# A change to a kernel

A Trainium2 kernel in Tile for eight cores. Each change is traced through the code before it is run; then its result is given, and at the end why.

## The inputs

From the reference program:

~~~python
D_MODEL = 1024
BATCH = 1
SEQ = 512
DEPTH = 2
HEAD_DIM = 64
SWA_HEADS = 6
SWA_KV_HEADS = 2
SWA_GROUP = SWA_HEADS // SWA_KV_HEADS
SWA_WINDOW = 128
DIL_WINDOWS = (128, 512, 2048)
DIL_RATES = (1, 4, 16)
DIL_GROUPS = 3
DIL_HEADS_PER_GROUP = 2
DIL_HEADS = DIL_GROUPS * DIL_HEADS_PER_GROUP
MEM_HEADS = 4
MEM_LEN = 256
N_BUCKETS = 32
MAX_DISTANCE = 2048
SELF_HEADS = SWA_HEADS + DIL_HEADS
FFN_DIM = 2816
BLOCK = 128
N_BRANCH = 3
N_SANDWICH = 6
EPS = 1e-6
A_Q = SWA_HEADS * HEAD_DIM
A_KV = SWA_KV_HEADS * HEAD_DIM
B_W = DIL_HEADS * HEAD_DIM
C_W = MEM_HEADS * HEAD_DIM
P_IN = A_Q + 2 * A_KV + 3 * B_W + C_W
kernel_name = "hybrid_swa_dilated_memory_macaron_block"
_drawn_inputs = setup_float32
def setup_float32(seed: int = 0) -> dict:
    key = jax.random.key(0)
    ks = jax.random.split(key, 20)
    f32 = jnp.float32
    def nrm(k, shape, fan_in):
        return jax.random.normal(k, shape, f32) * (fan_in ** -0.5)
    return {
        "x": jax.random.normal(ks[0], (BATCH, SEQ, D_MODEL), f32),
        "mem": jax.random.normal(ks[1], (BATCH, MEM_LEN, D_MODEL), f32),
        "rel_bias": 0.5 * jax.random.normal(ks[2], (N_BUCKETS, SELF_HEADS), f32),
        "norm_gain": 1.0 + 0.05 * jax.random.normal(ks[3], (DEPTH, N_SANDWICH, D_MODEL), f32),
        "mem_norm_gain": 1.0 + 0.05 * jax.random.normal(ks[4], (DEPTH, D_MODEL), f32),
        "w_ffn1_in": nrm(ks[5], (DEPTH, D_MODEL, 2 * FFN_DIM), D_MODEL),
        "w_ffn1_out": nrm(ks[6], (DEPTH, FFN_DIM, D_MODEL), FFN_DIM),
        "w_in": nrm(ks[7], (DEPTH, D_MODEL, P_IN), D_MODEL),
        "sinks": 0.5 * jax.random.normal(ks[8], (DEPTH, SWA_HEADS), f32),
        "w_mem_kv": nrm(ks[9], (DEPTH, D_MODEL, 2 * C_W), D_MODEL),
        "w_gate": nrm(ks[10], (DEPTH, D_MODEL, N_BRANCH * D_MODEL), D_MODEL),
        "b_gate": 0.01 * jax.random.normal(ks[11], (DEPTH, N_BRANCH, D_MODEL), f32),
        "w_br_a": nrm(ks[12], (DEPTH, A_Q, D_MODEL), A_Q),
        "w_br_b": nrm(ks[13], (DEPTH, B_W, D_MODEL), B_W),
        "w_br_c": nrm(ks[14], (DEPTH, C_W, D_MODEL), C_W),
        "w_o": nrm(ks[15], (DEPTH, D_MODEL, D_MODEL), D_MODEL),
        "w_ffn2_in": nrm(ks[16], (DEPTH, D_MODEL, 2 * FFN_DIM), D_MODEL),
        "w_ffn2_out": nrm(ks[17], (DEPTH, FFN_DIM, D_MODEL), FFN_DIM),
    }
def setup_float32(seed=0):
    import zlib
    import numpy as np
    out = dict(_drawn_inputs(seed))
    spreads = {}
    factors = {'sinks': 5.46, 'b_gate': 8.0}
    for name, (base, spread) in spreads.items():
        noise = np.random.default_rng([zlib.crc32(name.encode()), seed]).standard_normal(out[name].shape)
        drawn = base * np.exp(spread * noise) if base else spread * noise
        out[name] = __import__('jax').numpy.asarray(drawn.astype(out[name].dtype))
    for name, factor in factors.items():
        out[name] = (out[name] * factor).astype(out[name].dtype)
    return out
def setup_inputs():
    return {k: jnp.asarray(v).astype(jnp.bfloat16) for k, v in setup_float32(0).items()}
~~~

## The kernel

This version passes the check below. Parts that the changes do not touch are left out, as marked.

~~~python
import numpy as np
from contextlib import ExitStack
from concourse import mybir, bass
BF = mybir.dt.bfloat16
F32 = mybir.dt.float32
ALU = mybir.AluOpType
ACT = mybir.ActivationFunctionType
AX = mybir.AxisListType
EPS = 1e-6
NEG = -1e30
RG = [list(range(8))]
H = 352
MT = [(0, 128), (128, 128), (256, 96)]
DEPTH = 2
TOP, LEN = 511, 1024
def input_shard_spec():
    A = ("core_a", "core_b", "hbm")
    return {
        "w_ffn1_out": (None, A, None),
        "w_ffn2_out": (None, A, None),
        "w_gate": (None, None, A),
        "w_mem_kv": ("core_a", None, ("core_b", "hbm")),
        "mem_norm_gain": ("core_a", None),
    }
def _take(g, n):
    for _ in range(n):
        if next(g, 1) is not None:
            return
        yield
def _bucket(dist):
    max_exact = 16
    d = np.maximum(dist, 1).astype(np.float32)
    large = max_exact + (np.log(d / np.float32(max_exact)) / np.float32(np.log(2048 / max_exact))
                         * np.float32(16)).astype(np.int32)
    large = np.minimum(large, 31)
    return np.where(dist < max_exact, dist, large)
def _onehot(valid):
    oh = np.zeros((33, LEN), np.float32)
    for u in range(LEN):
        d = TOP - u
        if valid(d):
            oh[_bucket(np.array([d]))[0], u] = 1.0
        else:
            oh[32, u] = 1.0
    return oh
def _consts():
    import ml_dtypes
    bf = ml_dtypes.bfloat16
    oh = np.concatenate([
        _onehot(lambda d: 0 <= d <= 127),
        _onehot(lambda d: 0 <= d <= 128),
        _onehot(lambda d: d >= 0 and d % 4 == 0 and d <= 512),
        _onehot(lambda d: d >= 0 and d % 16 == 0 and d <= 2048),
    ], axis=1).astype(bf)
    idx = np.arange(128)
    ident = np.eye(128, dtype=np.float32)
    flip = np.zeros((128, 128), np.float32)
    flip[idx, (idx // 32) * 32 + 31 - idx % 32] = 1.0
    perm = np.zeros((128, 128), np.float32)
    perm[idx, (idx % 4) * 32 + idx // 4] = 1.0
    pair = (idx[:, None] % 32 == idx[None, :] % 32).astype(np.float32) / 1024
    pair0 = (idx[:, None] // 4 == idx[None, :] % 32).astype(np.float32) / 1024
    fold = (idx[:, None] // 64 * 32 + idx[:, None] % 32 == np.arange(64)[None, :]).astype(np.float32)
    blk = (idx[:, None] // 32 % 2 == idx[None, :] // 64).astype(np.float32)
    return oh, np.concatenate([ident, flip, perm, blk, fold], axis=1).astype(bf), np.concatenate([pair0, pair], axis=1)
def kernel(tc, ins, outs):
    nc = tc.nc
    out = outs[0]
    oh_np, id_np, pair_np = _consts()
    oh_d = nc.inline_tensor(oh_np, name="c_onehot")
    id_d = nc.inline_tensor(id_np, name="c_ident")
    pr_d = nc.inline_tensor(pair_np, name="c_pair")
    vec_d = nc.dram_tensor("bias_vecs", [12, LEN], BF)
    pid = nc.sync.partition_id()
    g3, g6 = (pid >= 3), (pid >= 6)
    o_q1 = 128 * pid - 64 * ((pid >= 1) + (pid >= 2)) + 384 * g3 + 768 * g6
    o_q2 = o_q1 + 192 - 128 * g3
    o_kv = 128 * pid + 384 + 512 * (pid >= 1) - 896 * (pid >= 4) + 768 * (pid >= 5)
    o_q1 = o_q1.with_bounds(min_val=0, max_val=1920)
    o_q2 = o_q2.with_bounds(min_val=64, max_val=1984)
    o_kv = o_kv.with_bounds(min_val=384, max_val=1664)
    DEP = mybir.DependencyInfo(mybir.DependencyClass.Sync, mybir.DependencyReason.DATA)
    with ExitStack() as es:
        cp = es.enter_context(tc.sbuf_pool(name="const", bufs=1))
        wp = es.enter_context(tc.sbuf_pool(name="wts", bufs=1))
        fw = es.enter_context(tc.sbuf_pool(name="ffnw", bufs=2))
        xp = es.enter_context(tc.sbuf_pool(name="xchg", bufs=1))
        wk = es.enter_context(tc.sbuf_pool(name="work", bufs=1))
        pp = es.enter_context(tc.psum_pool(name="mm", bufs=3))
        pt = es.enter_context(tc.psum_pool(name="tp", bufs=1))
        def mmt(h, shape=(128, 512), dt=F32):
            return pp.tile(list(shape), dt, name=f"mm{h}", tag=f"mm{h}")
        def tpt(h, shape, dt=BF):
            return pt.tile(list(shape), dt, name=f"tp{h}", tag=f"tp{h}")
        def wt(h, name, shape, dt, bufs=1):
            return wk.tile(list(shape), dt, name=f"{name}{h}", tag=f"{name}{h}", bufs=bufs)
        warm = cp.tile([128, 1], F32, name="warm")
        nc.vector.memset(warm[:], 0.0)
        nc.scalar.activation(warm[:], warm[:], ACT.Exp)
        x, xbs = [], []
        for h in range(2):
            xb = wt(h, "xb", (128, 256), BF)
            src = ins["x"][0, bass.ds(pid * 32 + 256 * h, 32), :].rearrange("t (f c) -> (t f) c", f=4)
            nc.sync.dma_start(out=xb[:], in_=src)
            xbs.append(xb)
            if h == 0:
                pairs = cp.tile([128, 256], F32, name="pairs")
                nc.sync.dma_start(out=pairs[:], in_=pr_d[:, :])
                idf = cp.tile([128, 576], BF, name="idf")
                nc.sync.dma_start(out=idf[:], in_=id_d[:, :])
        ident, flip, perm = idf[:, 0:128], idf[:, 128:256], idf[:, 256:384]
        blk, fold = idf[:, 384:512], idf[:, 512:576]
        pair0, pairm = pairs[:, 0:128], pairs[:, 128:256]
        grow = cp.tile([104, 128], BF, name="grow")
        nc.scalar.dma_start(out=grow[0:96, :], in_=ins["norm_gain"].rearrange("l i (k p) -> (l i k) p", p=128))
        nc.scalar.dma_start(out=grow[96:104, :], in_=ins["mem_norm_gain"].rearrange("l (k p) -> (l k) p", p=128))
        relb = cp.tile([33, 12], BF, name="relb")
        nc.vector.memset(relb[32:33, :], NEG)
        nc.scalar.dma_start(out=relb[0:32, :], in_=ins["rel_bias"][:, :])
        oht = wp.tile([33, 4 * LEN], BF, name="oht")
        nc.scalar.dma_start(out=oht[:], in_=oh_d[:, :])
        pending = []
        def pace(inst, n=1):
            for _ in range(n):
                if pending:
                    d = pending.pop(0)()
                    tc.add_manual_dep(d.ins, inst.ins.name, DEP, reason="pace weight loads")
        def queue_load(o, i):
            pending.append(lambda: nc.sync.dma_start(out=o, in_=i))
        def load_ffn(l, which):
            win, wout = ins[f"w_ffn{which}_in"], ins[f"w_ffn{which}_out"]
            wi = fw.tile([128, 8, 2, H], BF, name="wi", tag="wi")
            src = win[l].rearrange("(k p) (two n) -> p k two n", p=128, two=2)
            for k in [*range(0, 8, 2), *range(1, 8, 2)]:
                queue_load(wi[:, k], src[:, k, :, bass.ds(pid * H, H)])
            wo = fw.tile([128, 3, 1024], BF, name="wo", tag="wo")
            for m, (o, n) in enumerate(MT):
                queue_load(wo[0:n, m, :], wout[l, o:o + n, :])
            return wi, wo
        def load_in(l):
            src = ins["w_in"][l].rearrange("(k p) n -> p k n", p=128)
            tq = wp.tile([128, 8, 2, 64], BF, name="w_q", tag="w_q", bufs=2)
            tk = wp.tile([128, 8, 128], BF, name="w_kv", tag="w_kv", bufs=2)
            for k in range(0, 8, 4):
                queue_load(tk[:, k:k + 4], src[:, k:k + 4, bass.ds(o_kv, 128)])
            for k in range(0, 8, 4):
                for a, o in enumerate((o_q1, o_q2)):
                    queue_load(tq[:, k:k + 4, a], src[:, k:k + 4, bass.ds(o, 64)])
            g = wp.tile([128, 8, 384], BF, name="w_g", tag="w_g", bufs=2)
            src = ins["w_gate"][l].rearrange("(k p) n -> p k n", p=128)
            for k in range(0, 8, 2):
                queue_load(g[:, k:k + 2], src[:, k:k + 2])
            return tk, tq, g
        def load_out(l):
            br = wp.tile([128, 8, 1024], BF, name="w_br", tag="w_br")
            for hh in range(2):
                queue_load(br[64 * hh:64 * hh + 64, 0:3, :],
                           ins["w_br_a"][l, 192 * hh:192 * hh + 192, :].rearrange("(i d) n -> d i n", d=64))
            b = ins["w_br_b"][l].rearrange("(k p) n -> p k n", p=128)
            for k in range(3):
                queue_load(br[:, 3 + k, :], b[:, k])
            b = ins["w_br_c"][l].rearrange("(k p) n -> p k n", p=128)
            for k in range(2):
                queue_load(br[:, 6 + k, :], b[:, k])
            o = wp.tile([128, 8, 1024], BF, name="w_o", tag="w_o")
            src = ins["w_o"][l].rearrange("(k p) n -> p k n", p=128)
            for k in range(8):
                queue_load(o[:, k], src[:, k])
            return br, o
        ffn_w = load_ffn(0, 1)
        while pending:
            pending.pop(0)()
        ones128 = cp.tile([128, 128], BF, name="ones128")
        nc.gpsimd.memset(ones128[:], 1.0)
        mhalf = cp.tile([128, 1], F32, name="mhalf")
        nc.gpsimd.memset(mhalf[:], -0.5)
        evec = cp.tile([128, 8], F32, name="evec")
        nc.gpsimd.memset(evec[:], 0.0)
        for j, e in ((0, 4 * EPS), (3, EPS), (4, EPS), (7, EPS)):
            nc.gpsimd.memset(evec[:, j:j + 1], e)
        s3 = [cp.tile([128, 1], F32, name=f"s3{h}") for h in range(2)]
        Qbs = []
        for h in range(2):
            Qb = cp.tile([128, 8, 2, 32], BF, name=f"Qb{h}")
            nc.gpsimd.memset(Qb[:], 0.0)
            Qbs.append(Qb)
        for h in range(2):
            t = cp.tile([128, 256], F32, name=f"x{h}")
            px = mmt(h, (128, 256))
            nc.tensor.matmul(px[:], lhsT=perm, rhs=xbs[h][:], start=True, stop=True)
            nc.vector.tensor_copy(t[:], px[:])
            x.append(t)
        gps = tpt(1, (128, 104))
        nc.tensor.transpose(gps[:], grow[:], ident[0:104, 0:104])
        gT = cp.tile([128, 104], F32, name="gT")
        nc.vector.tensor_copy(gT[:], gps[:])
        behind = {}
        res_last = [None]
        def after(what, inst):
            d = behind.pop(what, None)
            if d is not None:
                tc.add_manual_dep(inst.ins, d.ins.name,
                                  mybir.DependencyInfo(mybir.DependencyClass.NoSync, mybir.DependencyReason.DATA),
                                  reason="issue order")
        def square_of(src, h):
            with tc.high_priority():
                junk = wt(h, "junk", (128, 256), BF)
                ss = wt(h, "ss", (128, 1), F32)
                nc.scalar.activation(junk[:], src, ACT.Square, accum_out=ss[:])
            return ss
        def rstd_of(ss, eps, h, pairm=pairm):
            with tc.high_priority():
                p = tpt(h, (128, 1), F32)
                nc.tensor.matmul(p[:], lhsT=pairm, rhs=ss[:], start=True, stop=True)
                v = wt(h, "var", (128, 1), F32)
                nc.vector.tensor_scalar_add(v[:], p[:], eps)
                r = wt(h, "rstd", (128, 1), F32)
                nc.gpsimd.tensor_tensor(out=r[:], in0=v[:], in1=mhalf[:], op=ALU.pow)
            return r
        def scaled(r, h):
            with tc.high_priority():
                xn = wt(h, "xn", (128, 256), BF)
                after("xn", nc.vector.tensor_scalar_mul(xn[:], x[h][:], r))
            return xn
        def send_h(xn, l, i, h):
            hgs = []
            hT = wt(h, "hT", (128, 2, 4, 32), BF)
            c0 = (l * 6 + i) * 8
            with tc.high_priority():
                tp = tpt(h, (128, 2, 128))
                for j in range(2):
                    nc.tensor.transpose(tp[:, j, :], xn[:, 128 * j:128 * j + 128], ident)
                for j in range(2):
                    i_ = nc.vector.tensor_tensor(
                        out=hT[:, j], in0=tp[:, j].rearrange("p (f t) -> p f t", f=4),
                        in1=gT[:, c0:c0 + 8].rearrange("p (f j) -> p j f", f=4)[:, j].unsqueeze(2).to_broadcast([128, 4, 32]),
                        op=ALU.mult)
                    after("hT", i_)
            for j in range(2):
                hg = xp.tile([128, 8, 4, 32], BF, name=f"hg{h}{j}", tag=f"hg{h}{j}")
                exchange([(hg[:], hT[:, j], "repeat", "R p k t -> S p R k t")], 2 * h + j)
                hgs.append(hg)
            return [hgs[k % 2][:, :, k // 2, :] for k in range(8)]
        def exchange(pairs, stream):
            with tc.collective(replica_groups=RG, shared_outs=[p[0] for p in pairs], sems=1, stream=stream) as cc:
                (s,) = cc.sems
                inc = 0
                for (dst, src, kind, pat) in pairs:
                    inc += cc.remote_dma_broadcast_einops(dst, src, remote_sem=s, sizes={"j": 8} if "(j p)" in pat else None, **{kind: pat})
                cc.wait_inc(s, inc, acquire=[p[0] for p in pairs])
        def ffn_in(hg, wts, h, res):
            wi, wo = wts
            hid = wt(h, "hid", (128, 3, 256), BF)
            res["hid"] = hid
            def proj(dst, two, m, ks, first=True):
                o, n = MT[m]
                for k in ks:
                    last = nc.tensor.matmul(dst[0:n], lhsT=wi[:, k, two, o:o + n], rhs=hg[k],
                                            start=(first and k == 0), stop=(k == 7), skip_group_check=True)
                return last
            def glu_a(t, pa):
                with tc.high_priority():
                    nc.scalar.activation(t, pa, ACT.Tanh, scale=0.5)
                    nc.vector.scalar_tensor_tensor(out=t, in0=t, scalar=1.0, in1=pa, op0=ALU.add, op1=ALU.mult)
            def glu_b(t, pb, o):
                with tc.high_priority():
                    nc.vector.tensor_tensor(out=o, in0=t, in1=pb, op=ALU.mult)
            EV, OD = range(0, 8, 2), range(1, 8, 2)
            pa, pb = mmt(h), mmt(h)
            t = wt(h, "glu", (128, 512), F32)
            for p, two in ((pa, 0), (pb, 1)):
                for m in range(2):
                    last = proj(p[:, 256 * m:256 * m + 256], two, m, EV, m == 0)
                pace(last)
                yield
            for p, two in ((pa, 0), (pb, 1)):
                for m in range(2):
                    last = proj(p[:, 256 * m:256 * m + 256], two, m, OD)
                pace(last)
                if two == 0:
                    glu_a(t[:], pa[:])
                else:
                    glu_b(t[:], pb[:], hid[:, 0:2, :].rearrange("p m t -> p (m t)"))
                yield
            pa2, pb2 = mmt(h, (128, 256)), mmt(h, (128, 256))
            t2 = wt(h, "pn", (128, 256), F32)
            pace(proj(pa2, 0, 2, [*EV, *OD]))
            glu_a(t2[0:96], pa2[0:96])
            yield
            pace(proj(pb2, 1, 2, [*EV, *OD]))
            glu_b(t2[0:96], pb2[0:96], hid[0:96, 2, :])
            yield
        def ffn_out(res, wts, h):
            wi, wo = wts
            hid = res["hid"]
            part = xp.tile([128, 2, 8, 128], BF, name=f"part{h}", tag=f"part{h}")
            res["recv"] = []
            def mms(po, c, sg, ms):
                for m in ms:
                    o, n = MT[m]
                    for s in range(4):
                        t0 = 32 * (4 * sg + s)
                        for f in range(4):
                            last = nc.tensor.matmul(po[32 * f:32 * f + 32, s, :], lhsT=hid[0:n, m, t0:t0 + 32],
                                                    rhs=wo[0:n, m, 256 * f + 128 * c:256 * f + 128 * c + 128],
                                                    start=(m == 0 and s == 0), stop=(m == 2),
                                                    tile_position=(0, 32 * f), skip_group_check=True)
                return last
            def done(po, c, sg):
                if sg and c:
                    nc.vector.tensor_copy(part[:, c, 4 * sg:4 * sg + 4, :], po[:])
                else:
                    nc.scalar.copy(part[:, c, 4 * sg:4 * sg + 4, :], po[:])
            def send(c):
                recv = xp.tile([128, 8, 128], BF, name=f"recv{h}{c}", tag=f"recv{h}{c}")
                exchange([(recv[:], part[:, c], "rearrange", "R p S c -> S p R c")], 2 * h + c)
                res["recv"].append(recv)
            pos = [mmt(h, (128, 4, 128)) for _ in range(2)]
            for sg in range(2):
                mms(pos[sg], 0, sg, (0, 1))
                yield
            for sg in range(2):
                last = mms(pos[sg], 0, sg, (2,))
                done(pos[sg], 0, sg)
            pace(last)
            send(0)
            yield
            for sg in range(2):
                po = mmt(h, (128, 4, 128))
                last = mms(po, 1, sg, (0, 1, 2))
                done(po, 1, sg)
                if sg == 0:
                    yield
            pace(last)
            send(1)
            yield
        def stats(y, c0, n, l, ii, coef, nxt, h, res):
            if c0 == 0:
                res["yg"] = wt(h, "pn", (128, 256), F32)
                res["st"] = []
            yg = res["yg"][:, c0:c0 + n]
            st = wt(h, f"st{len(res['st'])}", (128, 3), F32)
            res["st"].append(st)
            with tc.high_priority():
                j1 = wt(h, "junk", (128, 256), BF)
                nc.vector.scalar_tensor_tensor(out=yg, in0=y, scalar=coef, in1=gB[:, l, ii, c0:c0 + n], op0=ALU.mult, op1=ALU.mult)
                nc.scalar.activation(j1[:, 0:n], y, ACT.Square, accum_out=st[:, 0:1])
                if nxt is not None:
                    j2 = wt(h, "xn", (128, 256), BF)
                    nc.scalar.activation(j1[:, 0:n], yg, ACT.Square, accum_out=st[:, 2:3])
                    nc.vector.scalar_tensor_tensor(out=j2[:, 0:n], in0=x[h][:, c0:c0 + n], scalar=2.0, in1=yg,
                                                   op0=ALU.mult, op1=ALU.mult, accum_out=st[:, 1:2])
        def norms(ev, nxt, h, res):
            sts = res["st"]
            with tc.high_priority():
                p = tpt(h, (128, 4), F32)
                if nxt is None:
                    for j, st in enumerate(sts):
                        nc.tensor.matmul(p[:, 0:1], lhsT=pairm, rhs=st[:, 0:1], start=(j == 0), stop=(j == len(sts) - 1))
                else:
                    nc.tensor.matmul(p[:, 3:4], lhsT=pairm, rhs=s3[h][:], start=True, stop=True, skip_group_check=True)
                    for j, st in enumerate(sts):
                        nc.tensor.matmul(p[:, 0:3], lhsT=pairm, rhs=st[:], start=False, stop=(j == len(sts) - 1), skip_group_check=True)
                n = 1 if nxt is None else 4
                v = wt(h, "var", (128, 4), F32)
                nc.vector.tensor_tensor(out=v[:, 0:n], in0=p[:, 0:n], in1=ev[:, 0:n], op=ALU.add)
                r = wt(h, "rstd", (128, 3), F32)
                nc.gpsimd.tensor_tensor(out=r[:, 0:1], in0=v[:, 0:1], in1=mhalf[:], op=ALU.pow)
                if nxt is None:
                    xo = res["xo"] = wt(h, "xn", (128, 256), BF)
                    nc.vector.scalar_tensor_tensor(out=xo[:], in0=res["yg"][:], scalar=r[:, 0:1], in1=x[h][:], op0=ALU.mult, op1=ALU.add)
                    return
                nc.vector.scalar_tensor_tensor(out=r[:, 1:2], in0=v[:, 2:3], scalar=r[:, 0:1], in1=v[:, 1:2], op0=ALU.mult, op1=ALU.add)
                nc.vector.scalar_tensor_tensor(out=r[:, 1:2], in0=r[:, 1:2], scalar=r[:, 0:1], in1=v[:, 3:4], op0=ALU.mult, op1=ALU.add)
                nc.vector.tensor_scalar_max(r[:, 1:2], r[:, 1:2], EPS)
                nc.gpsimd.tensor_tensor(out=r[:, 2:3], in0=r[:, 1:2], in1=mhalf[:], op=ALU.pow)
# ... lines 377 to 382 left out
            yield
        def sum_x2(h):
            j = wt(h, "junk", (128, 256), BF)
            nc.scalar.activation(j[:], x[h][:], ACT.Square, accum_out=s3[h][:])
        def ffn_post(res, l, which, h, nxt):
            ii = 0 if which == 1 else 2
            for c in range(2):
                y = tpt(h, (128, 128), F32) if c == 0 else mmt(h, (128, 128))
                for r in range(8):
                    last = nc.tensor.matmul(y[:], lhsT=ident, rhs=res["recv"][c][:, r, :], start=(r == 0), stop=(r == 7), skip_group_check=True)
                res_last[0] = last
                stats(y[:], 128 * c, 128, l, ii, 0.5, nxt, h, res)
                yield
            yield from norms(evec[:, 0:4], nxt, h, res)
        bias = []
        def prep_bias_vecs():
            for ty, (h0, h1) in enumerate(((0, 6), (6, 8), (8, 10), (10, 12))):
                n = h1 - h0
                vs = wt(0, "bv", (6, LEN), BF, bufs=3)
                for c in range(0, LEN, 512):
                    pv = mmt(1)
                    nc.tensor.matmul(pv[0:n, :], lhsT=relb[:, h0:h1], rhs=oht[:, ty * LEN + c:ty * LEN + c + 512],
                                     start=True, stop=True)
                    nc.scalar.copy(vs[0:n, c:c + 512], pv[0:n, :])
                nc.sync.dma_start(out=vec_d[h0:h1, :], in_=vs[0:n, :])
                yield
        def prep_bias():
            for h in range(2):
                nk = 256 * (h + 1)
                b = cp.tile([128, 3, nk], BF, name=f"bias{h}")
                for part_, (r0, hs, step_) in enumerate(((0, 3, 1), (6, 1, 2))):
                    for a in range(2):
                        base = vec_d[r0 + hs * a, bass.ds(TOP - 31 - 256 * h - pid * 32, nk)]
                        src = bass.AP(base.tensor, base.offset, [[1, 32], [step_ * LEN, 3], [1, nk]])
                        o0 = 64 * part_ + 32 * a
                        nc.sync.dma_start(out=b[o0:o0 + 32, :, :], in_=src)
                bias.append(b)
        memkv = cp.tile([128, 8, 256], BF, name="memkv")
        vcs = []
        def prep_mem():
            scr = wp.tile([128, 7168], BF, name="scr2")
            memT = scr[:, 0:2048].rearrange("p (k m) -> p k m", k=8)
            mkv = scr[:, 2048:3072].rearrange("p (k n) -> p k n", k=8)
            mbs = [scr[:, 3072 + 1024 * mt:4096 + 1024 * mt] for mt in range(2)]
            for mt in range(2):
                nc.sync.dma_start(out=mbs[mt], in_=ins["mem"][0, 128 * mt:128 * mt + 128, :])
            nc.sync.dma_start(out=mkv, in_=ins["w_mem_kv"][0].rearrange("(k p) n -> p k n", p=128))
            yield
            mns = []
            for mt in range(2):
                mn = scr[:, 5120 + 1024 * mt:6144 + 1024 * mt]
                ss = wt(mt, "mss", (128, 1), F32)
                tc.keep_in_program_order(nc.scalar.activation(mn, mbs[mt], ACT.Square, accum_out=ss[:]))
                r = wt(mt, "mr", (128, 1), F32)
                tc.keep_in_program_order(nc.vector.tensor_scalar(out=r[:], in0=ss[:], scalar1=1.0 / 1024, scalar2=EPS,
                                                                 op0=ALU.mult, op1=ALU.add))
                nc.gpsimd.tensor_tensor(out=r[:], in0=r[:], in1=mhalf[:], op=ALU.pow)
                nc.vector.tensor_scalar_mul(mn, mbs[mt], r[:])
                mns.append(mn)
                yield
            for mt in range(2):
                for hf in range(2):
                    tp = tpt(1, (128, 4, 128))
                    for j in range(4):
                        k = 4 * hf + j
                        nc.tensor.transpose(tp[:, j, :], mns[mt][:, 128 * k:128 * k + 128], ident)
                    nc.vector.tensor_tensor(
                        out=memT[:, 4 * hf:4 * hf + 4, 128 * mt:128 * mt + 128], in0=tp[:],
                        in1=gT[:, 96 + 4 * hf:100 + 4 * hf].unsqueeze(2).to_broadcast([128, 4, 128]), op=ALU.mult)
                    yield
            pk = mmt(0, (128, 256))
            for k in range(8):
                nc.tensor.matmul(pk[:], lhsT=mkv[:, k, :], rhs=memT[:, k, :], start=(k == 0), stop=(k == 7))
            ms = wt(1, "ms", (128, 256), BF)
            nc.scalar.copy(ms[:], pk[:])
            exchange([(memkv[:], ms[:], "repeat", "R p c -> S p R c")], 4)
            yield
            for l in range(2):
                vc = cp.tile([128, 2, 256], BF, name=f"vc{l}")
                tp = mmt(1, (128, 2, 256), BF)
                for mt in range(2):
                    for v in range(2):
                        nc.tensor.transpose(tp[:, mt, 128 * v:128 * v + 128], memkv[:, 4 * l + 2 + v, 128 * mt:128 * mt + 128], ident)
                nc.vector.tensor_copy(vc[:], tp[:])
                vcs.append(vc)
                yield
        gB = cp.tile([128, 2, 3, 256], BF, name="gB")
        brow = cp.tile([6, 128], BF, name="brow")
        nsink = cp.tile([64, 6], F32, name="nsink")
        bT = cp.tile([128, 6], F32, name="bT")
        snk = cp.tile([64, 6], BF, name="snk")
        def prep_small():
            ng = ins["norm_gain"]
            for f in range(4):
                base = ng[0, 1, 256 * f:256 * f + 256]
                src = bass.AP(base.tensor, base.offset, [[0, 32], [2048, 6], [1, 256]])
                nc.sync.dma_start(out=gB[32 * f:32 * f + 32].rearrange("p l i c -> p (l i) c"), in_=src)
            for l in range(2):
                nc.sync.dma_start(out=brow[3 * l:3 * l + 3, :],
                                  in_=ins["b_gate"][l].rearrange("i (k p) -> (i k) p", p=128)[bass.ds(pid * 3, 3), :])
            for hh in range(2):
                base = ins["sinks"][0, 3 * hh:3 * hh + 3]
                nc.sync.dma_start(out=snk[32 * hh:32 * hh + 32, :].rearrange("p (l i) -> p l i", l=2),
                                  in_=bass.AP(base.tensor, base.offset, [[0, 32], [6, 2], [1, 3]]))
        def prep_bT():
            tc.keep_in_program_order(nc.vector.tensor_scalar_mul(nsink[:], snk[:], -1.0))
            bps = tpt(1, (128, 6))
            nc.tensor.transpose(bps[:], brow[:], ident[0:6, 0:6])
            nc.vector.tensor_scalar_mul(bT[:], bps[:], 0.5)
        KV = xp.tile([128, 2, 8, 256], BF, name="KV")
        Vt = xp.tile([128, 2, 2, 4, 128], BF, name="Vt")
        def mix_kvq(s, h, w_kv, w_q):
            hg = s["hg"]
            kvp, qp = mmt(h, (128, 256)), mmt(h, (128, 256))
            EV, OD = range(0, 8, 2), range(1, 8, 2)
            def kv(ks_):
                for k in ks_:
                    last = nc.tensor.matmul(kvp[:], lhsT=w_kv[:, k, :], rhs=hg[k], start=(k == 0), stop=(k == 7))
                return last
            def q(ks_):
                for k in ks_:
                    last = nc.tensor.matmul(qp[:], lhsT=w_q[:, k].rearrange("p a c -> p (a c)"), rhs=hg[k],
                                            start=(k == 0), stop=(k == 7))
                return last
# ... lines 507 to 519 left out
        def mix_gates(s, l, h, w_g):
# ... lines 521 to 534 left out
            gr = xp.tile([128, 8, 96], BF, name=f"gr{h}", tag=f"gr{h}")
# ... lines 536 to 538 left out
        def attention(s, l, h):
# ... lines 540 to 546 left out
            D = wt(h, "D", (128, 4, 128), BF)
            PAIRS = [((i, 0), (3 + i, 1 + i)) for i in range(3)]
# ... lines 549 to 577 left out
            lo, hi = slice(0, 64), slice(64, 128)
            with tc.high_priority():
                nc.vector.tensor_reduce(mj[hi, 0:1], negm[hi, 0:3], axis=AX.X, op=ALU.min)
                nc.vector.tensor_tensor(out=nm[:], in0=negm[lo, 0:3], in1=ns, op=ALU.min)
                nc.vector.tensor_scalar(out=fe[hi], in0=negm[hi, 0:3].unsqueeze(1).to_broadcast([64, 2, 3]), scalar1=-1.0,
                                        scalar2=mj[hi, 0:1], op0=ALU.mult, op1=ALU.add)
                nc.vector.tensor_tensor(out=fe[lo, 0, :], in0=nm[:], in1=negm[lo, 0:3], op=ALU.subtract)
                d0 = nc.vector.tensor_tensor(out=fe[lo, 1, :], in0=nm[:], in1=ns, op=ALU.subtract)
                nc.scalar.activation(fe[:], fe[:], ACT.Exp)
                nc.vector.tensor_tensor(out=wd[:], in0=dn[:, 0:3], in1=fe[:, 0, :], op=ALU.mult)
                nc.vector.tensor_tensor(out=wd[lo], in0=wd[lo], in1=fe[lo, 1, :], op=ALU.add)
                nc.vector.tensor_reduce(mj[hi, 1:2], wd[hi], axis=AX.X, op=ALU.add)
                nc.vector.reciprocal(wd[lo], wd[lo])
                nc.vector.reciprocal(mj[hi, 1:2], mj[hi, 1:2])
                nc.vector.tensor_tensor(out=r4[lo, 0:3], in0=wd[lo], in1=fe[lo, 0, :], op=ALU.mult)
                d1 = nc.vector.tensor_scalar_mul(r4[hi, 0:3], fe[hi, 0, :], mj[hi, 1:2])
                ds = [nc.vector.tensor_scalar_mul(D[:, i, :], ident, r4[:, i:i + 1]) for i in range(3)]
                behind["xn"], behind["hT"] = (d0, d1)[h], ds[0]
            nc.vector.reciprocal(r4[:, 3:4], dn[:, 3:4])
            nc.vector.tensor_scalar_mul(D[:, 3, :], ident, r4[:, 3:4])
            yield
            vps = tpt(h, (128, 8, 128))
            for t2 in range(2):
                for v in range(4):
                    last = nc.tensor.transpose(vps[:, 4 * t2 + v, :], KV[:, h, 4 + v, 128 * t2:128 * t2 + 128], ident)
            pace(last)
            tc.keep_in_program_order(nc.scalar.copy(Vt[:, h].rearrange("p a v c -> p (a v c)"), vps[:].rearrange("p v c -> p (v c)")))
            yield
            def flipped(P, i, n, on_act):
                ps = mmt(h, (128, n, 128))
                for t in range(n):
                    last = nc.tensor.matmul(ps[:, t, :], lhsT=P[:, 128 * t:128 * t + 128], rhs=D[:, i, :], start=True, stop=True,
                                            skip_group_check=True)
                pace(last)
                PT = wt(h, "PT", (128, 4, 128), BF, bufs=3)
                if on_act:
                    nc.scalar.copy(PT[:, 0:n, :], ps[:])
                else:
                    nc.vector.tensor_copy(PT[:, 0:n, :], ps[:])
                return PT
            def pv(pr, v_of, PT, c0, n):
                for hh in range(2):
                    for t in range(n):
                        nc.tensor.matmul(od[64 * hh:64 * hh + 64, 32 * pr:32 * pr + 32], lhsT=v_of(t)[:, 64 * hh:64 * hh + 64],
                                         rhs=PT[:, t, c0 + 32 * hh:c0 + 32 * hh + 32], start=(t == 0), stop=(t == n - 1),
                                         tile_position=(0, 64 * hh), skip_group_check=True)
            def weighted(i, PT):
                pv(i, lambda t: Vt[:, t // 2, t % 2, 0, :], PT, 0, nt)
                pv(3 + i, lambda t: Vt[:, t // 2, t % 2, 1 + i, :], PT, 64, nt)
            PTm = flipped(Pm[:], 3, 2, True)
            yield
            PT0 = flipped(Ps[0], 0, nt, True)
            yield
            PT1 = flipped(Ps[1], 1, nt, False)
            yield
            od = tpt(h, (128, 256), F32)
            for p_ in range(2):
                pv(6 + p_, lambda t: vcs[l][:, t, 128 * p_:128 * p_ + 128], PTm, 64 * p_, 2)
            PT2 = flipped(Ps[2], 2, nt, True)
            weighted(0, PT0)
            yield
# ... lines 639 to 645 left out
        def mix_merge(s, l, h, wts):
# ... lines 647 to 652 left out
            for b, (k0, k1) in enumerate(((0, 3), (3, 6), (6, 8))):
                bp = mmt(h, (128, 256))
                for t in range(8):
                    for k in range(k0, k1):
                        last = nc.tensor.matmul(bp[:, 32 * t:32 * t + 32], lhsT=br[:, k, 128 * t:128 * t + 128], rhs=oT[:, k, :],
                                                start=(k == k0), stop=(k == k1 - 1), skip_group_check=True)
                pace(last)
                nc.vector.tensor_tensor(out=acc[b], in0=g[:, 256 * b:256 * b + 256], in1=bp[:], op=ALU.mult)
                if b == 1:
                    nc.vector.tensor_tensor(out=acc[0], in0=acc[0], in1=acc[1], op=ALU.add)
                if b < 2:
                    yield
            mg = wt(h, "mg", (128, 256), BF)
            nc.vector.tensor_tensor(out=mg[:], in0=acc[0], in1=acc[2], op=ALU.add)
            yield
            y = mmt(h, (128, 256))
            for k in range(8):
                for f in range(4):
                    last = nc.tensor.matmul(y[32 * f:32 * f + 32, :], lhsT=mg[:, 32 * k:32 * k + 32], rhs=wo[:, k, 256 * f:256 * f + 256],
                                            start=(k == 0), stop=(k == 7), tile_position=(0, 32 * f), skip_group_check=True)
            pace(last)
            stats(y[:], 0, 256, l, 1, 1.0, (l, 4), h, s)
            yield
            yield from norms(evec[:, 4:8], (l, 4), h, s)
        def step(g, n=1):
            for _ in range(n):
                if next(g, 1) is not None:
                    return
        def drain(*gs):
            for g in gs:
                for _ in g:
                    pass
        def weave(pattern, **gs):
            for c in pattern:
                next(gs[c], None)
            drain(*gs.values())
        def flush(left=0):
            while len(pending) > left:
                pending.pop(0)()
        def store(h, behind_=None):
            xo = st[h]["xo"]
            xg = xp.tile([128, 8, 256], BF, name=f"xg{h}", tag=f"part{h}")
            o = out[0, 256 * h:256 * h + 256, :].rearrange("(r t) c -> t r c", r=8)
            for j in range(2):
                exchange([(xg[64 * j:64 * j + 64], xo[64 * j:64 * j + 64], "repeat", "R p c -> S p R c")], 2 * h + j)
            yield
            for f in range(4):
                eng = nc.scalar if f % 2 else nc.sync
                d = eng.dma_start(out=o[:, :, 256 * f:256 * f + 256], in_=xg[32 * f:32 * f + 32])
                if h == 0:
                    tc.add_manual_dep(d.ins, res_last[0].ins.name, DEP, reason="behind the other half's exchange")
        A, B = dict(), dict()
        st = (A, B)
        es.enter_context(tc.manual_schedule(engines={mybir.EngineType.PE}))
        bvec = prep_bias_vecs()
        rs = [rstd_of(square_of(xbs[h][:], h), EPS, h, pair0) for h in range(2)]
        xn = scaled(rs[0][:], 0)
        next(bvec)
        A["hg"] = send_h(xn, 0, 0, 0)
        next(bvec)
        xn = scaled(rs[1][:], 1)
        B["hg"] = send_h(xn, 0, 0, 1)
        drain(bvec)
        for h in range(2):
            sum_x2(h)
        prep_small()
        mem = prep_mem()
        next(mem)
        w_kv, w_q, w_g = load_in(0)
        flush()
        postB = iter(())
        for l in range(DEPTH):
            fA = ffn_in(A["hg"], ffn_w, 0, A)
            weave("fffppfpffopoooo", f=fA, p=postB, o=ffn_out(A, ffn_w, 0))
            fB = ffn_in(B["hg"], ffn_w, 1, B)
            pA = ffn_post(A, l, 1, 0, (l, 2))
            oB = ffn_out(B, ffn_w, 1)
            if l == 0:
                prep_bias()
                weave("mmfmfmfmfmppfpmfoopooo", f=fB, m=_take(mem, 7), p=pA, o=oB)
                prep_bT()
                w_out = load_out(0)
            else:
                weave("ffffppfpfoopooo", f=fB, p=pA, o=oB)
            flush(15)
            ffn_w2 = load_ffn(l, 2)
            pB = ffn_post(B, l, 1, 1, (l, 2))
            aA = attention(A, l, 0)
            weave("kkppgpgaaapaga", k=mix_kvq(A, 0, w_kv, w_q), p=pB, g=mix_gates(A, l, 0, w_g), a=_take(aA, 5))
            weave("mamamaaakak", a=aA, k=mix_kvq(B, 1, w_kv, w_q), m=mem)
            flush(11)
            mA = mix_merge(A, l, 0, w_out)
            weave("mmmgmaamaggmaaaaaa", g=mix_gates(B, l, 1, w_g), m=mA, a=attention(B, l, 1))
            flush()
            if l + 1 < DEPTH:
                nxt = load_ffn(l + 1, 1)
                w_kv, w_q, w_g = load_in(l + 1)
            weave("ffmmmfmfmffomoooo", f=ffn_in(A["hg"], ffn_w2, 0, A), m=mix_merge(B, l, 1, w_out), o=ffn_out(A, ffn_w2, 0))
            if l + 1 < DEPTH:
                w_out = load_out(l + 1)
            fB = ffn_in(B["hg"], ffn_w2, 1, B)
            last_l = l + 1 == DEPTH
            pA = ffn_post(A, l, 2, 0, None if last_l else (l + 1, 0))
            oB = ffn_out(B, ffn_w2, 1)
            weave("ffffppfpfoopooo", f=fB, p=pA, o=oB)
            postB = ffn_post(B, l, 2, 1, None if last_l else (l + 1, 0))
            if last_l:
                sA = store(0)
                next(sA)
                for _ in range(2):
                    next(postB)
                drain(sA)
                drain(postB)
                drain(store(1))
            else:
                flush(25)
                ffn_w = nxt
~~~

## The check

Each version is built for the chip and then run in the instruction-level simulator with its race detector on. The run must end, and the outputs must be finite and agree with the reference within bounds. A version can fail by a data race, a semaphore race, a deadlock, NaN or inf, wrong values, a read of memory that it has not written, or a refusal by the build. The simulator fills memory that was never written with NaN and refuses most reads of bytes that still belong to an earlier tile. Tile gives a tile its slot at its first write; tiles of one tag take their slots in the order in which the code first writes them, while other ready work may be reordered; a deadlock over slots is found when the kernel is built.

## Change 1, to the kernel above

~~~diff
--- before.py
+++ after.py
@@ -71,14 +71,6 @@
     id_d = nc.inline_tensor(id_np, name="c_ident")
     pr_d = nc.inline_tensor(pair_np, name="c_pair")
     vec_d = nc.dram_tensor("bias_vecs", [12, LEN], BF)
-    pid = nc.sync.partition_id()
-    g3, g6 = (pid >= 3), (pid >= 6)
-    o_q1 = 128 * pid - 64 * ((pid >= 1) + (pid >= 2)) + 384 * g3 + 768 * g6
-    o_q2 = o_q1 + 192 - 128 * g3
-    o_kv = 128 * pid + 384 + 512 * (pid >= 1) - 896 * (pid >= 4) + 768 * (pid >= 5)
-    o_q1 = o_q1.with_bounds(min_val=0, max_val=1920)
-    o_q2 = o_q2.with_bounds(min_val=64, max_val=1984)
-    o_kv = o_kv.with_bounds(min_val=384, max_val=1664)
     DEP = mybir.DependencyInfo(mybir.DependencyClass.Sync, mybir.DependencyReason.DATA)
     with ExitStack() as es:
         cp = es.enter_context(tc.sbuf_pool(name="const", bufs=1))
@@ -98,22 +90,35 @@
         nc.vector.memset(warm[:], 0.0)
         nc.scalar.activation(warm[:], warm[:], ACT.Exp)
         x, xbs = [], []
-        for h in range(2):
-            xb = wt(h, "xb", (128, 256), BF)
-            src = ins["x"][0, bass.ds(pid * 32 + 256 * h, 32), :].rearrange("t (f c) -> (t f) c", f=4)
-            nc.sync.dma_start(out=xb[:], in_=src)
-            xbs.append(xb)
-            if h == 0:
-                pairs = cp.tile([128, 256], F32, name="pairs")
-                nc.sync.dma_start(out=pairs[:], in_=pr_d[:, :])
-                idf = cp.tile([128, 576], BF, name="idf")
-                nc.sync.dma_start(out=idf[:], in_=id_d[:, :])
+        xin = wp.tile([128, 8, 1024], BF, name="xin", tag="w_br")
+        def load_x(h):
+            for t in (2 * h, 2 * h + 1):
+                nc.sync.dma_start(out=xin[:, t], in_=ins["x"][0, 128 * t:128 * t + 128, :])
+        load_x(0)
+        pid = nc.sync.partition_id()
+        g3, g6 = (pid >= 3), (pid >= 6)
+        o_q1 = 128 * pid - 64 * ((pid >= 1) + (pid >= 2)) + 384 * g3 + 768 * g6
+        o_q2 = o_q1 + 192 - 128 * g3
+        o_kv = 128 * pid + 384 + 512 * (pid >= 1) - 896 * (pid >= 4) + 768 * (pid >= 5)
+        o_q1 = o_q1.with_bounds(min_val=0, max_val=1920)
+        o_q2 = o_q2.with_bounds(min_val=64, max_val=1984)
+        o_kv = o_kv.with_bounds(min_val=384, max_val=1664)
+        pairs = cp.tile([128, 128], F32, name="pairs")
+        idf = cp.tile([128, 576], BF, name="idf")
+        def load_rows():
+            for h in range(2):
+                xb = wt(h, "xb", (128, 256), BF)
+                nc.sync.dma_start(out=xb[:], in_=ins["x"][0, bass.ds(pid * 32 + 256 * h, 32), :].rearrange("t (f c) -> (t f) c", f=4))
+                xbs.append(xb)
+            nc.sync.dma_start(out=pairs[:], in_=pr_d[:, 128:256])
+            load_x(1)
         ident, flip, perm = idf[:, 0:128], idf[:, 128:256], idf[:, 256:384]
         blk, fold = idf[:, 384:512], idf[:, 512:576]
-        pair0, pairm = pairs[:, 0:128], pairs[:, 128:256]
+        pairm = pairs[:, :]
         grow = cp.tile([104, 128], BF, name="grow")
         nc.scalar.dma_start(out=grow[0:96, :], in_=ins["norm_gain"].rearrange("l i (k p) -> (l i k) p", p=128))
         nc.scalar.dma_start(out=grow[96:104, :], in_=ins["mem_norm_gain"].rearrange("l (k p) -> (l k) p", p=128))
+        nc.scalar.dma_start(out=idf[:], in_=id_d[:, :])
         relb = cp.tile([33, 12], BF, name="relb")
         nc.vector.memset(relb[32:33, :], NEG)
         nc.scalar.dma_start(out=relb[0:32, :], in_=ins["rel_bias"][:, :])
@@ -168,6 +173,9 @@
                 queue_load(o[:, k], src[:, k])
             return br, o
         ffn_w = load_ffn(0, 1)
+        for _ in range(8):
+            pending.pop(0)()
+        load_rows()
         while pending:
             pending.pop(0)()
         ones128 = cp.tile([128, 128], BF, name="ones128")
@@ -184,12 +192,6 @@
             Qb = cp.tile([128, 8, 2, 32], BF, name=f"Qb{h}")
             nc.gpsimd.memset(Qb[:], 0.0)
             Qbs.append(Qb)
-        for h in range(2):
-            t = cp.tile([128, 256], F32, name=f"x{h}")
-            px = mmt(h, (128, 256))
-            nc.tensor.matmul(px[:], lhsT=perm, rhs=xbs[h][:], start=True, stop=True)
-            nc.vector.tensor_copy(t[:], px[:])
-            x.append(t)
         gps = tpt(1, (128, 104))
         nc.tensor.transpose(gps[:], grow[:], ident[0:104, 0:104])
         gT = cp.tile([128, 104], F32, name="gT")
@@ -202,21 +204,6 @@
                 tc.add_manual_dep(inst.ins, d.ins.name,
                                   mybir.DependencyInfo(mybir.DependencyClass.NoSync, mybir.DependencyReason.DATA),
                                   reason="issue order")
-        def square_of(src, h):
-            with tc.high_priority():
-                junk = wt(h, "junk", (128, 256), BF)
-                ss = wt(h, "ss", (128, 1), F32)
-                nc.scalar.activation(junk[:], src, ACT.Square, accum_out=ss[:])
-            return ss
-        def rstd_of(ss, eps, h, pairm=pairm):
-            with tc.high_priority():
-                p = tpt(h, (128, 1), F32)
-                nc.tensor.matmul(p[:], lhsT=pairm, rhs=ss[:], start=True, stop=True)
-                v = wt(h, "var", (128, 1), F32)
-                nc.vector.tensor_scalar_add(v[:], p[:], eps)
-                r = wt(h, "rstd", (128, 1), F32)
-                nc.gpsimd.tensor_tensor(out=r[:], in0=v[:], in1=mhalf[:], op=ALU.pow)
-            return r
         def scaled(r, h):
             with tc.high_priority():
                 xn = wt(h, "xn", (128, 256), BF)
@@ -248,6 +235,48 @@
                 for (dst, src, kind, pat) in pairs:
                     inc += cc.remote_dma_broadcast_einops(dst, src, remote_sem=s, sizes={"j": 8} if "(j p)" in pat else None, **{kind: pat})
                 cc.wait_inc(s, inc, acquire=[p[0] for p in pairs])
+        def first_h(h, res):
+            with tc.high_priority() if h == 0 else ExitStack():
+                X = [xin[:, 2 * h + t, :] for t in range(2)]
+                ss = wt(h, "ss2", (128, 2), F32)
+                j0, j1 = [wt(0, "bv", (128, LEN), BF, bufs=3) for _ in range(2)]
+                nc.scalar.activation(j0[:], X[0], ACT.Square, accum_out=ss[:, 0:1])
+                nc.vector.scalar_tensor_tensor(out=j1[:], in0=X[1], scalar=1.0, in1=X[1], op0=ALU.mult, op1=ALU.mult,
+                                               accum_out=ss[:, 1:2])
+                r = wt(h, "ssr", (128, 2), F32)
+                nc.vector.tensor_scalar(out=r[:], in0=ss[:], scalar1=1.0 / 1024, scalar2=EPS, op0=ALU.mult, op1=ALU.add)
+                nc.gpsimd.tensor_tensor(out=r[:], in0=r[:], in1=mhalf[:].to_broadcast([128, 2]), op=ALU.pow)
+                for t in range(2):
+                    nc.vector.tensor_scalar_mul(X[t], X[t], r[:, t:t + 1])
+            yield
+            hgs = []
+            for j in range(2):
+                with tc.high_priority() if h == 0 else ExitStack():
+                    ps = tpt(h, (128, 4, 256)) if j == 0 else mmt(1, (128, 4, 256), BF)
+                    for t in range(2):
+                        for kk in range(4):
+                            k = 2 * kk + j
+                            nc.tensor.transpose(ps[:, kk, 128 * t:128 * t + 128], X[t][:, 128 * k:128 * k + 128], ident)
+                    hg = xp.tile([128, 8, 4, 32], BF, name=f"hg{h}{j}", tag=f"hg{h}{j}")
+                    for kk in range(4):
+                        o, i = hg[:, :, kk, :], ps[:, kk, :].rearrange("p (r t) -> p r t", r=8)
+                        if kk < 2:
+                            nc.vector.tensor_scalar_mul(o, i, gT[:, 2 * kk + j:2 * kk + j + 1])
+                        else:
+                            nc.scalar.activation(o, i, ACT.Copy, scale=gT[:, 2 * kk + j:2 * kk + j + 1])
+                    hgs.append(hg)
+                if h or j:
+                    res["hg"] = [hgs[k % 2][:, :, k // 2, :] for k in range(8)] if j else None
+                yield
+        def rows():
+            for h in range(2):
+                t = cp.tile([128, 256], F32, name=f"x{h}")
+                px = mmt(1, (128, 256))
+                nc.tensor.matmul(px[:], lhsT=perm, rhs=xbs[h][:], start=True, stop=True)
+                nc.vector.tensor_copy(t[:], px[:])
+                x.append(t)
+                sum_x2(h)
+            yield
         def ffn_in(hg, wts, h, res):
             wi, wo = wts
             hid = wt(h, "hid", (128, 3, 256), BF)
@@ -697,7 +726,7 @@
                 exchange([(xg[64 * j:64 * j + 64], xo[64 * j:64 * j + 64], "repeat", "R p c -> S p R c")], 2 * h + j)
             yield
             for f in range(4):
-                eng = nc.scalar if f % 2 else nc.sync
+                eng = nc.scalar if f % 2 and h else nc.sync
                 d = eng.dma_start(out=o[:, :, 256 * f:256 * f + 256], in_=xg[32 * f:32 * f + 32])
                 if h == 0:
                     tc.add_manual_dep(d.ins, res_last[0].ins.name, DEP, reason="behind the other half's exchange")
@@ -705,16 +734,11 @@
         st = (A, B)
         es.enter_context(tc.manual_schedule(engines={mybir.EngineType.PE}))
         bvec = prep_bias_vecs()
-        rs = [rstd_of(square_of(xbs[h][:], h), EPS, h, pair0) for h in range(2)]
-        xn = scaled(rs[0][:], 0)
+        fh = [first_h(h, (A, B)[h]) for h in range(2)]
+        next(fh[0])
         next(bvec)
-        A["hg"] = send_h(xn, 0, 0, 0)
-        next(bvec)
-        xn = scaled(rs[1][:], 1)
-        B["hg"] = send_h(xn, 0, 0, 1)
-        drain(bvec)
-        for h in range(2):
-            sum_x2(h)
+        drain(fh[0])
+        next(fh[1])
         prep_small()
         mem = prep_mem()
         next(mem)
@@ -723,7 +747,10 @@
         postB = iter(())
         for l in range(DEPTH):
             fA = ffn_in(A["hg"], ffn_w, 0, A)
-            weave("fffppfpffopoooo", f=fA, p=postB, o=ffn_out(A, ffn_w, 0))
+            if l == 0:
+                weave("fvfvftvtfrffooooo", f=fA, v=bvec, t=fh[1], r=rows(), o=ffn_out(A, ffn_w, 0))
+            else:
+                weave("fffppfpffopoooo", f=fA, p=postB, o=ffn_out(A, ffn_w, 0))
             fB = ffn_in(B["hg"], ffn_w, 1, B)
             pA = ffn_post(A, l, 1, 0, (l, 2))
             oB = ffn_out(B, ffn_w, 1)
~~~

### Trace

1. The diff, hunk by hunk.
 - The `pid` arithmetic moves below `load_x(0)`, with the same formulas and bounds.
 - A new tile `xin` [128, 8, 1024] bf16 takes pool `wts`, tag `w_br`; `load_x(h)` fills slices 2h and 2h+1. `pairs` shrinks to [128, 128], loaded from `pr_d[:, 128:256]`. `idf` moves to the scalar queue. `load_rows` loads `xb0`, `xb1`, `pairs` and `load_x(1)`.
 - Eight weight loads are popped, then `load_rows()`, then the rest.
 - The early loop that filled `x` goes; `square_of` and `rstd_of` go.
 - New generators are `first_h` (tags `ss2`, `ssr`, `bv0`, `tp0`/`tp1`, `mm1`, `hg{h}{j}`) and `rows` (`mm1`, `x0`, `x1`, `s3`).
 - `store(0)` issues all its DMAs from sync.
 - The start sequence and the first weave of l = 0 change.

2. Names and Python order. `pid` is used by `load_ffn` and `load_rows`, both called after it is assigned. `rows` calls `sum_x2`, defined later in `kernel` but before the weave runs. `pairm = pairs[:, :]` is taken before the DMA is traced, but it is only an access pattern; `load_rows()` writes the bytes before `norms` reads them. `idf` is written by `nc.scalar.dma_start(out=idf[:], in_=id_d[:, :])`, ahead of the `gps` transpose. No printed caller of `square_of`, `rstd_of` or `pair0` remains; norms lines 377 to 382 are left out, and nothing is assumed about them.

3. Which weights do the eight pops cover? `load_ffn` queues 8 `wi` loads and then 3 `wo` loads. The first eight are all of `wi`; the remaining three follow `load_rows`. All eleven are issued.

4. Does `xin` collide with `br` under tag `w_br`? That tag has one slot of 8·1024·2 = 16384 bytes per partition, and `xin` has the same size. `xin` is first written by `load_x(0)`. `br` is created in `load_out(0)`, called after the first two weaves of l = 0. The last readers of `xin` are the transposes of `first_h(1)`, run at the second `t` of the first weave. `br`'s first write therefore comes later in program order and waits for `xin`'s release; nothing that `xin` needs depends on `br`. Slices 4 to 7 are never written, but `X = [xin[:, 2 * h + t, :] ...]` reaches only 0 to 3.

5. The arithmetic of `first_h`. X[t] holds tokens 256h + 128t + p, with 1024 channels each. ACT writes `ss[:, 0:1]`, DVE writes `ss[:, 1:2]`, both fp32 sums of squares. `r = ss/1024 + EPS`, then power -0.5 on GpSimd with SBUF operands, `mhalf` broadcast to [128, 2]. `mhalf` was set by memset earlier. The scaling is in place over exactly the same elements, so the two-port warning about partial overlap does not apply. The old path also rounded the normalised row to bf16 before the gain.

6. Do the indices of `hg` agree with the consumer? Take j = 1, kk = 2: k = 5, channels 640 to 767, gain column `gT[:, 5:6]`. `res["hg"][5]` is `hgs[1][:, :, 2, :]`, matching. In the old layout, partition block f held channels 256f + c, so k = 2f + j, and `gT` with c0 = 0 gave column 2f + j. Token: PSUM column 128t + p is split `(r t)` with r = 8 and t = 32, so column 32R + t is token 256h + 32R + t, the token core R formerly sent. First trip j = 0, kk = 0 gives k = 0; last j = 1, kk = 3 gives k = 7. All 8·4·32 elements of each `hg` are written, kk 0 and 1 by DVE, 2 and 3 by ACT.

7. PSUM legality. `ps` is [128, 4, 256] bf16, 2048 bytes, one bank, for both `tpt` and `mmt`. Transposes keep the bf16 dtype. Each writes 128 contiguous elements at an even offset, so the pairwise word writes of the Trainium skill's PSUM page land in place. DVE and ACT both read this bank, and that page warns that even two reads collide; Tile orders any same-bank pair of two engines within a tensor. Reading bf16 PSUM is legal on both. ACT's `scale=gT[...]` is a [128, 1] fp32 SBUF pointer, an operand the Trainium skill's activation-table page allows; that the builder takes it with `Copy` is not printed, and remains a small residue.

8. Generator counts. Pattern `fvfvftvtfrffooooo`: f six times, and `ffn_in` yields 2 + 2 + 1 + 1 = 6; v three times, after one `next(bvec)`, for 4 types; t twice, after one `next(fh[1])`; r once; o five times, and `ffn_out` yields 2 + 1 + 1 + 1 = 5. `hid` is complete before the first o. `A["hg"]` is set by `drain(fh[0])`, before `ffn_in(A["hg"], ...)`. `B["hg"]` becomes None at j = 0 and a list at j = 1, before `ffn_in(B["hg"], ...)`.

9. Can slots deadlock? Tag `mm1` has 3 slots. First writes in order: pv0a, pv0b, fh0's j = 1 tile, pv1a, pv1b, pv2a, pv2b, pv3a, pv3b, or with the last pair and fh1 placed by the pattern: v, v, t (on `tp1`), v, t (`mm1`), then r's two `px`. Each is freed by ACT or DVE copies that need no later PE work. Tag `bv0`, three slots: j0 and j1 of h = 0, vs0, j0 and j1 of h = 1, vs1, vs2, vs3. The scratch tiles have no reader; each vs is freed by its DMA to `vec_d`. h = 1's scratch waits only for `load_x(1)`, traced long before. `tp1`: `gps`, freed by the copy to `gT`, then fh1's tile. No edge points back to later PE work, so no cycle forms.

10. Moved waits. `vec_d` was fully written before `prep_small`; now the first weave drains `bvec`, and `prep_bias()` is called after it, so the DRAM write still precedes the read in trace order. `x[h]` and `s3[h]` are written in `rows`, in the first weave; their first readers, `stats` and `norms` for half 0, run in the second weave. The matmul in `rows` reads `xb` from `load_rows` and `perm` from `idf`.

11. The lost first exchanges on `hg`. The removed `send_h` calls took their `wait_inc` with them, but the new `hg` is filled locally and no remote write feeds it. The next tile of the tag is filled remotely by an exchange naming it in `shared_outs`, whose ready signal follows the release of the local tile's matmul readers. All cores run the same sequence, so streams still match. `x` is not in `input_shard_spec`, and the old code indexed its rows by `pid`, so all 512 rows are present on each core.

12. Space and store. `bv0` stays 2048 bytes per partition per slot, since the free size is unchanged; `ss2` and `ssr` are tiny and `pairs` loses 512 bytes. In `store`, f = 1 and 3 of half 0 move to the sync queue, with the same data and the same manual dependency on `res_last`.

13. Weighing. No race, unwritten read, cycle or wrong index emerged. The riskiest new access is `xin` in the slot of `w_br`; `w_out = load_out(0)`, traced after both weaves, closes it through slot release. What remains is the builder's view of `ACT.Copy` with a pointer scale. The forecast is a pass.

Verdict before the run: it passes the check (chance of passing: 84 in 100).

### Result

The version passed the check.

## Why change 1 passed

A near version read memory that it had not written, or went out of bounds:

~~~text
concourse.bass_interp.WorkerFailure: Worker process crashed during simulation: 1 (exit code 1), 2 (exit code 1), 3 (exit code 1), 4 (exit code 1), 5 (exit code 1), 6 (exit code 1), 7 (exit code 1), 8 (exit code 1)
Worker 1 raised RuntimeError: Attempt to read data for sbuf tensor hid0_265 (id: 48) accessed memory that's uninitialized
(The other workers' errors are in this exception's `raised`, and on stderr.)
~~~

From that version to this one:

~~~diff
--- before.py
+++ after.py
@@ -749,5 +749,5 @@
             fA = ffn_in(A["hg"], ffn_w, 0, A)
             if l == 0:
-                weave("fvfvftvtfrfooooo", f=fA, v=bvec, t=fh[1], r=rows(), o=ffn_out(A, ffn_w, 0))
+                weave("fvfvftvtfrffooooo", f=fA, v=bvec, t=fh[1], r=rows(), o=ffn_out(A, ffn_w, 0))
             else:
                 weave("fffppfpffopoooo", f=fA, p=postB, o=ffn_out(A, ffn_w, 0))
~~~

The place that could most easily break is the first weave of layer 0, where `ffn_out` must not run ahead of `ffn_in`.

`ffn_in` has six yields. The sixth `next` runs the `pb2` projection and `glu_b(t2[0:96], pb2[0:96], hid[0:96, 2, :])`, the only writer of the third block of `hid`. `ffn_out` takes five steps. Its first two use `mms(pos[sg], 0, sg, (0, 1))`; the third runs `(2,)` and reads `hid[0:96, 2, ...]`.

`"fvfvftvtfrffooooo"` holds six f before the first o, so every block is written before it is read.

The near pattern, `"fvfvftvtfrfooooo"`, holds five. The sixth body then ran only in `drain(*gs.values())`, after all five o. This was the first use of `hid0`, so the third o read bytes nobody had written; the message names `hid0_265` as uninitialized.

The rule comes from the code and the message: Tile orders a read behind writes traced before it, and a writer traced later gives it no data. The passing kernel's `"fffppfpffopoooo"` also places six f before its first o.

On a chip. No chip run of this version is shown, and a pass in the simulator leaves that open.

The trace in hindsight. Step 8 decided it: six f against six yields, and "`hid` is complete before the first o" is exactly what the near version broke.

Step 9 is false where it says of the scratch that "h = 1's scratch waits only for" its input load. `bv0` has `bufs=3`; j0 and j1 of h = 0 and `vs0` fill it, so j0 and j1 of h = 1 also wait for released slots. No cycle follows, since those releases need no later PE work.

Step 10 is slightly false where it calls `stats` and `norms` the first readers: `sum_x2`, called in `rows`, reads `x[h]` first. It is traced right after the write of `x[h]`, so the order still holds.

Step 11 rests partly on a guess about the ready signal and on left-out lines of `norms`. The pass settles, for the simulator, step 7's doubt about `ACT.Copy` with a pointer scale.

To carry over. When a weave pattern is rewritten, count each letter against the generator's yields, and check that the step writing the last block of a shared tile comes before the step that first reads it; for a reader in the same pattern, the closing drain runs too late.
